# A change to a kernel

A Trainium2 kernel in Tile. Each change is traced through the code before it is run; then its result is given, and at the end why.

## The inputs

From the reference program:

~~~python
D_MODEL = 1024
BATCH = 1
SEQ = 2048
DEPTH = 1
D_INNER = 2 * D_MODEL
M_WIDTH = D_INNER // 2
M_HEADS = 4
M_DV = M_WIDTH // M_HEADS
M_DQK = M_DV // 2
M_QK = M_HEADS * M_DQK
M_CHUNK = 128
GATE_CAP = 15.0
S_WIDTH = D_INNER - M_WIDTH
S_HEADDIM = 64
S_HEADS = S_WIDTH // S_HEADDIM
S_GROUPS = 2
S_STATE = 128
S_CONV = 4
S_CHUNK = 128
S_CONV_CH = S_WIDTH + 2 * S_GROUPS * S_STATE
EPS = 1e-6
IN_SIZES = (M_QK, M_QK, M_WIDTH, M_HEADS, M_HEADS, M_WIDTH, M_WIDTH, S_WIDTH, S_CONV_CH, S_HEADS)
D_IN_PROJ = sum(IN_SIZES)
SPLIT_POINTS = tuple(int(p) for p in np.cumsum(IN_SIZES)[:-1])
kernel_name = "hymba_mlstm_ssd_parallel_heads"
_first_inputs = setup_inputs
~~~

The reference program's inputs, by name, type and shape:

~~~text
x: float32 [1, 2048, 1024]
norm_w: float32 [1, 1024]
w_in: float32 [1, 1024, 6680]
b_igate: float32 [1, 4]
b_fgate: float32 [1, 4]
conv_w: float32 [1, 1536, 4]
conv_b: float32 [1, 1536]
dt_bias: float32 [1, 16]
a_log: float32 [1, 16]
d_skip: float32 [1, 16]
mlstm_norm_w: float32 [1, 1024]
ssd_norm_w: float32 [1, 1024]
w_out: float32 [1, 2048, 1024]
final_norm_w: float32 [1024]
~~~

## The kernel

This version passes the check below. Parts that the changes do not touch are left out, as marked.

~~~python
import math
from contextlib import ExitStack
import concourse.bass as bass
import concourse.tile as tile
from concourse import mybir
from concourse._compat import with_exitstack
from concourse.masks import make_identity
F32 = mybir.dt.float32
F32R = mybir.dt.float32r
BF16 = mybir.dt.bfloat16
AF = mybir.ActivationFunctionType
ALU = mybir.AluOpType
PSUM = bass.MemoryType.PSUM
DRAM = bass.MemoryType.DRAM
P = 128
DM = 1024
KT = DM // P
SEQ = 2048
TB = 512
NTB = SEQ // TB
NCH = TB // P
NBLK = SEQ // P
SUP = 2 * TB
NSUP = SEQ // SUP
MH = 4
DV = 256
SH = 16
SG = 2
HPG = SH // SG
HD = 64
GW = HPG * HD
CAP = 15.0
EPS = 1e-6
OFF_Q, OFF_K, OFF_V, OFF_I, OFF_O, OFF_ZM, OFF_ZS, OFF_X, OFF_DT = (
    0, 512, 1024, 2048, 2056, 3080, 4104, 5128, 6664)
OFF_B = OFF_X + 1024
OFF_C = OFF_B + 256
NG = 24
NEG = -1.0e30
NV = DV + 2
QS = float(P) ** -0.5
LOG1P = [2.0 / (2 * i + 1) for i in range(8)]
PHASES = ["h0", "g0", "h1", "h2", "h3", "g1"]
RNAMES = ["R11", "R21", "T2", "T3", "T1", "R22", "T4"]
USE = ["L11", "L12", "S2", "S3", "S1", "S4", "L22"]
def bc(ap, n):
    return ap.unsqueeze(len(ap.shape)).broadcast_to(list(ap.shape) + [n])
def pair_cols(ph):
    n = int(ph[1])
    if ph[0] == "h":
        return [("oz", 0, OFF_O + n * DV, OFF_ZM + n * DV),
                ("oz", 1, OFF_O + n * DV + P, OFF_ZM + n * DV + P),
                ("raw", 2, OFF_V + n * DV, OFF_V + n * DV + P),
                ("raw", 0, OFF_Q + n * P, OFF_K + n * P)]
    return [("conv", 2, OFF_X + n * GW, OFF_X + n * GW + P),
            ("conv", 4, OFF_X + n * GW + 2 * P, OFF_X + n * GW + 3 * P),
            ("conv", 0, OFF_B + n * P, OFF_C + n * P),
            ("zs", 6, OFF_ZS + n * GW, OFF_ZS + n * GW + P),
            ("zs", 8, OFF_ZS + n * GW + 2 * P, OFF_ZS + n * GW + 3 * P)]
@with_exitstack
def hybrid_layer(ctx, tc, x, norm_w, w_in, b_igate, b_fgate, conv_w, conv_b, dt_bias,
# ... lines 62 to 66 left out
    dram = ctx.enter_context(tc.tile_pool(name="dram", bufs=1, space=DRAM))
    cst = ctx.enter_context(tc.tile_pool(name="cst", bufs=1))
    psp = ctx.enter_context(tc.tile_pool(name="psp", bufs=4, space=PSUM))
    psr = ctx.enter_context(tc.tile_pool(name="psr", bufs=4, space=PSUM))
    sml = ctx.enter_context(tc.tile_pool(name="sml", bufs=1))
    main = ctx.enter_context(tc.tile_pool(name="main", bufs=1))
    def pj_tile():
        return psp.tile([P, TB], F32, tag="pj", name="pj")
    def rc_tile():
        return psr.tile([P, TB], F32, tag="rc", name="rc")
    def mk(shape, tag, bufs, nm, dt=F32):
        small = shape[-1] < 128 and len(shape) < 4 and math.prod(shape[1:]) < 100
        return (sml if small else main).tile(shape, dt, tag=tag, name=nm, bufs=bufs)
    def ot(nm, n=1024):
        return mk([P, SUP + 16], "o", 4, nm)[:, 0:n]
    def wt_(nm):
        return mk([P, 1024], "w", 3, nm)
    def tt_(nm):
        return mk([P, 1024], "t", 1, nm)
    def r2(nm, n=512):
        return mk([P, n], "r2", 7, nm)
    def r1(nm, n=NV):
        return mk([P, 272], "r1", 5, nm)[:, 0:n]
    def r5(nm, n=P):
        return mk([P, n], "r5", 9, nm)
    ident = cst.tile([P, P], F32, name="ident")
    make_identity(nc, ident)
    ones = cst.tile([P, P], F32, name="ones")
    nc.vector.memset(ones, 1.0)
    tri = cst.tile([P, P], F32, name="tri")
    nc.gpsimd.affine_select(out=tri, in_=ones, pattern=[[1, P]], compare_op=ALU.is_ge,
                            fill=0.0, base=0, channel_multiplier=-1)
    maskneg = cst.tile([P, P], F32, name="maskneg")
    nc.vector.tensor_scalar(maskneg, tri, -NEG, NEG, op0=ALU.mult, op1=ALU.add)
    mhalf = cst.tile([P, 1], F32, name="mhalf")
    nc.vector.memset(mhalf, -0.5)
    lns = cst.tile([P, 16], F32, name="lns")[:, 0:1]
    nc.vector.memset(lns, math.log(QS))
    gbias = cst.tile([P, NG], F32, name="gbias")
    abc = cst.tile([P, SH], F32, name="abc")
    dcol = cst.tile([P, SG, HPG // 2], F32, name="dcol")
    cw = cst.tile([P, 12, 4], F32, name="cw")
    cb = cst.tile([P, 12], F32, name="cb")
    nwo = cst.tile([P, 16], F32, name="nwo")
    nwc = cst.tile([P, KT], F32, name="nwc")
    halo = cst.tile([P, 12, 3], F32, name="halo")
    nc.vector.memset(halo, 0.0)
    mcar = cst.tile([MH, 1], F32, name="mcar")
    nc.vector.memset(mcar, 0.0)
    def load_consts():
        nc.sync.dma_start(gbias[:, 0:4], b_igate[0].partition_broadcast(P))
        nc.sync.dma_start(gbias[:, 4:8], b_fgate[0].partition_broadcast(P))
        nc.sync.dma_start(gbias[:, 8:24], dt_bias[0].partition_broadcast(P))
        nc.sync.dma_start(abc, a_log[0].partition_broadcast(P))
        nc.scalar.activation(abc, abc, AF.Exp)
        nc.vector.tensor_scalar_mul(abc, abc, -1.0)
        for i in range(2):
            nc.sync.dma_start(dcol[i * HD:(i + 1) * HD],
                              d_skip[0].rearrange("(g r i) -> i g r", g=SG, i=2)[i].partition_broadcast(HD))
        nc.sync.dma_start(cw, conv_w[0].rearrange("(t p) k -> p t k", p=P))
        nc.sync.dma_start(cb, conv_b[0].rearrange("(t p) -> p t", p=P))
        nc.sync.dma_start(nwo[:, 0:8], mlstm_norm_w[0].rearrange("(t p) -> p t", p=P))
        nc.sync.dma_start(nwo[:, 8:16], ssd_norm_w[0].rearrange("(t p) -> p t", p=P))
        nc.sync.dma_start(nwc, norm_w[0].rearrange("(t p) -> p t", p=P))
        nc.vector.tensor_scalar_mul(cw, cw, 0.5)
        nc.vector.tensor_scalar_mul(cb, cb, 0.5)
        nc.vector.tensor_scalar_mul(nwo[:, 0:8], nwo[:, 0:8], 0.25 * float(DV) ** 0.5)
        nc.vector.tensor_scalar_mul(nwo[:, 8:16], nwo[:, 8:16], 0.5)
    hd = [[dram.tile([P, 6, SUP], F32, name=f"hd{s}_{h}") for h in range(MH)] for s in range(NSUP)]
    gd = [[dram.tile([P, 10, SUP], F32, name=f"gd{s}_{g}") for g in range(SG)] for s in range(NSUP)]
    mixd = [[dram.tile([P, 8, P], F32, name=f"mix{j}_{c}") for c in range(NBLK)] for j in range(2)]
    mrowd = [dram.tile([2, MH, TB], F32, name=f"mrow{b}") for b in range(NTB)]
    arowd = [dram.tile([NCH, SH, P], F32, name=f"arow{b}") for b in range(NTB)]
    sumd = {}
    ymd = [dram.tile([P, DM], F32, name=f"ym{c}") for c in range(NBLK)]
    S = {}
    clock = [0]
    due = []
    hsd = {o: dram.tile([P, 2, 4, TB], F32, name="hs" + o) for o in RNAMES}
    cd = [dram.tile([P, NV], F32, name=f"cd{h}") for h in range(MH)]
    hdd = [dram.tile([P, GW], F32, name=f"hdd{g}") for g in range(SG)]
    wsd = [{o: dram.tile([P, 2, 4, TB], F32, name=f"ws{j}{o}") for o in RNAMES} for j in range(2)]
    S = {}
    clock = [0]
    due = []
    def later(n, fn):
        due.append((clock[0] + n, fn))
    def tick(n=1):
        clock[0] += n
        for t, fn in list(due):
            if t <= clock[0]:
                due.remove((t, fn))
                fn()
    def lview(ops, names, hi, lo):
        for i, o in enumerate(names):
            ops[o] = tuple(t[:, i * 512:(i + 1) * 512].rearrange("p (k c) -> p k c", k=4) for t in (hi, lo))
    def split(nm, src, n, ops, names):
        if n == 1024:
            hi, lo = (mk([P, n], "lw", 6, nm + k, F32R) for k in "hl")
        else:
            hi, lo = (mk([P, n], "lh", 3, nm + k, F32R) for k in "hl")
        nc.scalar.copy(hi, src)
        nc.vector.tensor_sub(lo, src, hi.bitcast(F32))
        lview(ops, names, hi, lo)
    def left_sums(ops, a, b, save=None):
        s = wt_("ls")
        nc.vector.tensor_add(s[:, 0:512], b[:, 0:512], b[:, 512:])
        split("la", a, 1024, ops, ["L11", "L12"])
        nc.vector.tensor_sub(s[:, 512:], s[:, 0:512], a[:, 0:512])
        yield
        split("lb", s, 1024, ops, ["S1", "S2"])
        nc.vector.tensor_sub(a[:, 0:512], a[:, 0:512], b[:, 0:512])
        nc.vector.tensor_sub(a[:, 512:], a[:, 512:], s[:, 512:])
        if save is not None:
            nc.sync.dma_start(save[:, 0, :], s)
        split("lc", b[:, 512:], 512, ops, ["L22"])
        yield
        split("ld", a, 1024, ops, ["S3", "S4"])
        if save is not None:
            nc.sync.dma_start(save[:, 1, :], a)
        yield
    def left_w(ops, s, ca, cb_):
        def wcols(c, r0=0):
            return w_in[r0:, c:c + P].rearrange("(k p) c -> p k c", p=P)
        a = wt_("wa")
        nc.sync.dma_start(a.rearrange("p (k c) -> p k c", k=8), wcols(ca))
        if s == 0:
            b = wt_("wb")
            nc.sync.dma_start(b.rearrange("p (k c) -> p k c", k=8), wcols(cb_))
            yield
            d = sumd[ca] = dram.tile([P, 2, 1024], F32, name=f"sum{ca}")
            yield from left_sums(ops, a, b, d)
            return
        s12 = wt_("s12")
        nc.sync.dma_start(s12, sumd[ca][:, 0, :])
        s34 = wt_("s34")
        nc.sync.dma_start(s34, sumd[ca][:, 1, :])
        yield
        split("la", a, 1024, ops, ["L11", "L12"])
        yield
        split("lb", s12, 1024, ops, ["S1", "S2"])
        l22 = r2("l22")
        nc.sync.dma_start(l22.rearrange("p (k c) -> p k c", k=4), wcols(cb_, 512))
        yield
        split("ld", s34, 1024, ops, ["S3", "S4"])
        split("lc", l22, 512, ops, ["L22"])
        yield
    def left_mix(ops, j, c):
        t = [wt_("mx0"), wt_("mx1")]
        for i in range(2):
            nc.sync.dma_start(t[i].rearrange("p (k c) -> p k c", k=8), mixd[j][c + i])
        yield
        yield from left_sums(ops, *t)
    def product(ps, L, R, start):
        lh, ll = L
        rh, rl = R
        for k in range(4):
            for n, (l, r) in enumerate(((lh, rh), (lh, rl), (ll, rh))):
                nc.tensor.matmul(ps, lhsT=l[:, k, :], rhs=r[:, k, :], start=start and k + n == 0,
                                 stop=k == 3 and n == 2, skip_group_check=True)
    def strassen(L, R, oa, ob, copy):
        pa = pj_tile()
        product(pa, L["L11"], R["R11"], True)
        nc.scalar.copy(oa[0], pa)
        yield
        ps = pj_tile()
        product(ps, L["L12"], R["R21"], True)
        nc.vector.tensor_add(oa[0], ps, oa[0])
        yield
        product(pa, L["S2"], R["T2"], False)
        nc.scalar.copy(ob[0], pa)
        yield
        pd = pj_tile()
        product(pd, L["S3"], R["T3"], True)
        yield
        product(pa, L["S1"], R["T1"], False)
        nc.scalar.copy(ob[1], pa)
        nc.vector.tensor_add(ob[1], pd, ob[1])
        yield
        product(pa, L["S4"], R["R22"], False)
        copy(oa[1], pa)
        yield
        product(pd, L["L22"], R["T4"], False)
        nc.vector.tensor_add(ob[0], pd, ob[0])
    def halves(t, o=0):
        return t[:, o:o + TB], t[:, o + TB:o + SUP]
    def evac_copy(dst, ps):
        nc.scalar.copy(dst, ps)
    def pair(L, R, s, ph, kind, j):
        n = int(ph[1])
        if kind == "conv":
            a, b = ot("ca", SUP + 3), ot("cbt", SUP + 3)
            yield from strassen(L, R, halves(a, 3), halves(b, 3), evac_copy)
            for i, raw in enumerate((a, b)):
                t = (8 + 2 * i + n) if j == 0 else n * 4 + j - 2 + i
                nc.scalar.copy(raw[:, 0:3], halo[:, t, :])
                nc.scalar.copy(halo[:, t, :], raw[:, SUP:SUP + 3])
                dst = tt_("cd")
                nc.scalar.activation(dst, raw[:, 0:SUP], AF.Identity, scale=cw[:, t, 0:1],
                                     bias=cb[:, t:t + 1])
                for q in range(1, 4):
                    nc.vector.scalar_tensor_tensor(dst, raw[:, q:q + SUP], cw[:, t, q:q + 1], dst,
                                                   op0=ALU.mult, op1=ALU.add)
                nc.scalar.activation(raw[:, 0:SUP], dst, AF.Tanh)
                nc.vector.scalar_tensor_tensor(raw[:, 0:SUP], raw[:, 0:SUP], 1.0, dst, op0=ALU.add, op1=ALU.mult)
                nc.sync.dma_start(gd[s][n][:, j + i, :], raw[:, 0:SUP])
            yield
            return
        a, b = ot("oa"), ot("ob")
        if kind == "oz":
            def first(dst, ps):
                nc.scalar.activation(dst, ps, AF.Tanh, scale=0.5)
            yield from strassen(L, R, halves(a), halves(b), first)
            nc.scalar.activation(a[:, 0:TB], a[:, 0:TB], AF.Tanh, scale=0.5)
            t = tt_("tz")
            nc.scalar.activation(t, b, AF.Tanh, scale=0.5)
            nc.vector.scalar_tensor_tensor(b, a, 1.0, b, op0=ALU.add, op1=ALU.mult)
            nc.vector.scalar_tensor_tensor(b, t, 1.0, b, op0=ALU.add, op1=ALU.mult)
            nc.sync.dma_start(hd[s][n][:, 4 + j, :], b)
        elif kind == "raw":
            yield from strassen(L, R, halves(a), halves(b), evac_copy)
            nc.sync.dma_start(hd[s][n][:, j, :], a)
            nc.sync.dma_start(hd[s][n][:, j + 1, :], b)
        else:
            yield from strassen(L, R, halves(a), halves(b), evac_copy)
            for i, z in enumerate((a, b)):
                t = tt_("tz")
                nc.scalar.activation(t, z, AF.Tanh, scale=0.5)
                nc.vector.scalar_tensor_tensor(z, t, 1.0, z, op0=ALU.add, op1=ALU.mult)
                nc.sync.dma_start(gd[s][n][:, j + i, :], z)
        yield
    def out_pair(L, R, j, c):
        a, b = ot("oa"), ot("ob")
        yield from strassen(L, R, halves(a), halves(b), evac_copy)
        for i, t in enumerate((a, b)):
            ct = c + i
            xt = tt_("xr")
            nc.sync.dma_start(xt, x[ct * P:(ct + 1) * P, :] if j == 0 else ymd[ct])
            if j == 0:
                nc.gpsimd.tensor_add(t, t, xt)
                nc.sync.dma_start(ymd[ct], t)
                continue
            (nc.gpsimd if i == 0 else nc.vector).tensor_add(t, t, xt)
            sq = mk([P, 1], "fsq", 2, "fsq")
            nc.scalar.activation(xt, t, AF.Square, accum_out=sq)
            nc.gpsimd.tensor_scalar(sq, sq, 1.0 / DM, EPS, op0=ALU.mult, op1=ALU.add)
            nc.gpsimd.tensor_tensor(sq, sq, mhalf, op=ALU.pow)
            nc.vector.scalar_tensor_tensor(t, t, sq, S["fw"], op0=ALU.mult, op1=ALU.mult)
            nc.sync.dma_start(out[ct * P:(ct + 1) * P, :], t)
        yield
    def right_tile(o):
        return tuple(mk([P, 4, TB], o + k, 1, o + k, F32R) for k in "hl")
    def refill(o, d):
        rt = right_tile(o)
        for i in range(2):
            nc.sync.dma_start(rt[i].bitcast(F32), d[o][:, i])
        return rt
    def halves_out(src, dst):
        t = mk([P, 2, 512], "t", 1, "hl", F32R)
        nc.scalar.copy(t[:, 0, :], src)
        nc.vector.tensor_sub(t[:, 1, :], src, t[:, 0, :].bitcast(F32))
        dst(t.bitcast(F32))
    def tok_norm(r0, nwb, t):
        nc.sync.dma_start(t, x[r0:r0 + P, :])
        ss = mk([P, 1], "ss", 4, "ss")
        jk = mk([P, DM], "r2", 7, "jk", BF16)
        nc.scalar.activation(jk, t, AF.Square, accum_out=ss)
        nc.gpsimd.tensor_scalar(ss, ss, 1.0 / DM, EPS, op0=ALU.mult, op1=ALU.add)
        nc.gpsimd.tensor_tensor(ss, ss, mhalf, op=ALU.pow)
        if nwb is not None:
            nc.vector.scalar_tensor_tensor(t, t, ss, nwb, op0=ALU.mult, op1=ALU.mult)
        else:
            nc.scalar.activation(t, t, AF.Copy, scale=ss)
    def tok_turn(t):
        q = []
        for kh in range(2):
            ps = rc_tile()
            for k in range(4):
                nc.tensor.transpose(ps[:, k * P:(k + 1) * P], t[:, (kh * 4 + k) * P:(kh * 4 + k + 1) * P], ident)
            q.append(ps)
        return q
    def start_h():
        R = {o: right_tile(o) for o in RNAMES}
        nwb = wt_("nwb")
        nc.sync.dma_start(nwb, norm_w[0].partition_broadcast(P))
        xs = []
        def put(o, c, src):
            hi, lo = (t[:, :, c * P:(c + 1) * P] for t in R[o])
            v = src.rearrange("p (k c) -> p k c", k=4)
            nc.scalar.copy(hi, v)
            nc.vector.tensor_sub(lo, v, hi.bitcast(F32))
        for c in range(NCH):
            xs.append(ot("xs"))
            tok_norm(c * P, nwb, xs[c])
            q = tok_turn(xs[c])
            put("R11", c, q[0])
            put("R21", c, q[1])
        yield R
        for c in range(NCH):
            xt = tt_("xt") if c % 2 == 0 else mk([P, HPG, P], "e4", 1, "xt").rearrange("p a b -> p (a b)")
            tok_norm(TB + c * P, nwb, xt)
            q2 = tok_turn(xt)
            q1 = tok_turn(xs[c])
            t12, t1, t2 = r2("t12"), r2("t1"), r2("t2")
            nc.scalar.copy(t12, q2[0])
            nc.vector.tensor_sub(t1, t12, q1[0])
            nc.vector.tensor_sub(t2, q2[1], t1)
            put("T2", c, t2)
            nc.vector.tensor_sub(t12, q2[1], t12)
            put("T3", c, t12)
            put("T1", c, t1)
            put("R22", c, q2[1])
            nc.vector.tensor_sub(t2, q1[1], t2)
            put("T4", c, t2)
        yield R
    def sums_out(q, dst):
        def put(o, t):
            halves_out(t, lambda v: dst(o, v))
        put("R11", q[0, 0])
        yield
        nc.vector.tensor_sub(q[0, 0], q[0, 1], q[0, 0])
        put("T1", q[0, 0])
        yield
        nc.vector.tensor_sub(q[0, 1], q[1, 1], q[0, 1])
        put("T3", q[0, 1])
        yield
        nc.vector.tensor_sub(q[0, 0], q[1, 1], q[0, 0])
        put("T2", q[0, 0])
        yield
        put("R22", q[1, 1])
        yield
        put("R21", q[1, 0])
        yield
        nc.vector.tensor_sub(q[1, 0], q[1, 0], q[0, 0])
        put("T4", q[1, 0])
        yield
    def next_h():
        for c in range(NCH):
            d = slice(c * P, (c + 1) * P)
            e = mk([P, HPG, P], "e4", 1, "qe").rearrange("p a b -> p (a b)")
            q = {(0, 0): e[:, 0:TB], (1, 0): e[:, TB:]}
            for i in range(2):
                if i:
                    for kh in range(2):
                        q[kh, 1] = mk([P, 6, P], "g3", 2, "qg").rearrange("p a b -> p (a b)")[:, 0:TB]
                xt = tt_("xt")
                tok_norm(SUP + i * TB + c * P, None, xt)
                for _ in range(4):
                    yield
                ps = tok_turn(xt)
                for kh in range(2):
                    for k in range(4):
                        m = slice(k * P, (k + 1) * P)
                        nc.scalar.activation(q[kh, i][:, m], ps[kh][:, m], AF.Copy,
                                             scale=nwc[:, kh * 4 + k:kh * 4 + k + 1])
            yield
            def dst(o, v):
                for i in range(2):
                    nc.sync.dma_start(hsd[o][:, i, :, d], v[:, i, :].rearrange("p (k c) -> p k c", k=4))
            yield from sums_out(q, dst)
    def next_w():
        for j in range(2):
            for k in range(4):
                e = mk([P, HPG, P], "e4", 1, "we").rearrange("p a b -> p (a b)")
                q = {(0, 0): e[:, 0:TB], (1, 0): e[:, TB:]}
                for b in range(2):
                    q[b, 1] = mk([P, 6, P], "g3", 2, "wg").rearrange("p a b -> p (a b)")[:, 0:TB]
                for a in range(2):
                    r = j * 8 + a * 4 + k
                    for b in range(2):
                        u = q[a, b]
                        nc.sync.dma_start(u, w_out[r * P:(r + 1) * P, b * TB:(b + 1) * TB])
                        nc.scalar.activation(u, u, AF.Copy, scale=nwo[:, r:r + 1])
                yield
                def dst(o, v):
                    nc.sync.dma_start(wsd[j][o][:, :, k, :], v)
                yield from sums_out(q, dst)
    def gates_mm(s, R):
        wg = r2("wg", 4 * 4 * NG)
        wv = wg.rearrange("p (o k c) -> p o k c", o=4, k=4)
        for o in range(2):
            for c0, w, o0 in ((OFF_I, 8, 0), (OFF_DT, SH, 8)):
                nc.sync.dma_start(wv[:, o, :, o0:o0 + w],
                                  w_in[o * 512:(o + 1) * 512, c0:c0 + w].rearrange("(k p) c -> p k c", p=P))
        nc.vector.tensor_add(wv[:, 2], wv[:, 0], wv[:, 1])
        nc.vector.tensor_scalar_mul(wv[:, 3], wv[:, 0], -1.0)
        wh = mk([P, 1024], "t", 1, "wgs", F32R) if s else mk([P, 6, P], "g3", 2, "wgs", F32R).rearrange("p a b -> p (a b)")
        hi, lo = wh[:, 0:16 * NG], wh[:, 16 * NG:32 * NG]
        nc.scalar.copy(hi, wg)
        nc.vector.tensor_sub(lo, wg, hi.bitcast(F32))
        hv, lv = (t.rearrange("p (o k c) -> p o k c", o=4, k=4) for t in (hi, lo))
        for i, jobs in enumerate((((0, "R11"), (1, "R21")), ((2, "R22"), (3, "T3")))):
            ps = rc_tile()
            for n, (o, r) in enumerate(jobs):
                rh, rl = R[r]
                for k in range(4):
                    p = ps[0:NG, :]
                    nc.tensor.matmul(p, lhsT=hv[:, o, k, :], rhs=rh[:, k, :], start=n == 0 and k == 0, stop=False)
                    nc.tensor.matmul(p, lhsT=hv[:, o, k, :], rhs=rl[:, k, :], start=False, stop=False)
                    nc.tensor.matmul(p, lhsT=lv[:, o, k, :], rhs=rh[:, k, :], start=False, stop=n == 1 and k == 3)
            g = r2("graw") if s else mk([P, 6, P], "g3", 2, "graw").rearrange("p a b -> p (a b)")[:, 0:TB]
            nc.scalar.copy(g[0:NG, :], ps[0:NG, :])
            S["graw", 2 * s + i] = g
            yield
    def gates(b):
        def gt(nm):
            return r5(nm, NCH * 20)
        g24 = S.pop(("graw", b))
        ps = rc_tile()
        for c in range(NCH):
            nc.tensor.transpose(ps[:, c * NG:(c + 1) * NG], g24[0:NG, c * P:(c + 1) * P], ident[0:NG, 0:NG])
        graw = r5("graw2", NCH * NG)
        gv = graw.rearrange("p (c n) -> p c n", n=NG)
        nc.vector.tensor_tensor(gv, ps[:, 0:NCH * NG].rearrange("p (c n) -> p c n", n=NG),
                                gbias.unsqueeze(1).broadcast_to([P, NCH, NG]), op=ALU.add)
        yf, th, e, z = gt("y"), gt("th"), gt("ge"), gt("gz")
        li = mk([P, NCH, MH], "li", 2, "li")
        y = yf.rearrange("p (c n) -> p c n", n=20)
        thv = th[:, 0:NCH * 8].rearrange("p (c n) -> p c n", n=8)
        nc.scalar.activation(thv, gv[:, :, 0:8], AF.Tanh, scale=1.0 / CAP)
        nc.vector.tensor_scalar_mul(li, thv[:, :, 0:4], CAP)
# ... lines 488 to 499 left out
        nc.vector.scalar_tensor_tensor(pl, pl, LOG1P[0], z, op0=ALU.add, op1=ALU.mult)
        sp = mk([P, NCH, 20], "sp", 4, "sp")
        nc.vector.scalar_tensor_tensor(sp.rearrange("p c n -> p (c n)"), yf, 0.0, pl,
                                       op0=ALU.max, op1=ALU.add)
# ... lines 504 to 506 left out
        nc.vector.tensor_mul(cs[:, :, 4:20], sp[:, :, 4:20],
                             abc.unsqueeze(1).broadcast_to([P, NCH, SH]))
        yield
        ps = rc_tile()
        n = NCH * 20
        nc.tensor.matmul(ps[:, 0:n], lhsT=tri, rhs=csf, start=True, stop=True)
        nc.tensor.matmul(ps[:, 128:128 + n], lhsT=ones, rhs=csf, start=True, stop=True)
        cum = mk([P, NCH, 20], "cum", 4, "cum")
        nc.vector.tensor_copy(cum.rearrange("p c n -> p (c n)"), ps[:, 0:n])
        totf = gt("tot")
# ... lines 517 to 519 left out
        ps = rc_tile()
        for c in range(NCH):
            nc.tensor.transpose(ps[0:SH, c * P:(c + 1) * P], cum[:, c, 4:20], ident)
        aT = r2("aT")[0:SH, :]
        nc.vector.tensor_copy(aT, ps[0:SH, :])
        nc.sync.dma_start(arowd[b].rearrange("c h l -> h c l"), aT.rearrange("h (c l) -> h c l", l=P))
        rows = []
        for src in (lambda c: cs[:, c, 0:4], lambda c: li[:, c, :], lambda c: cum[:, c, 0:4]):
            ps = rc_tile()
            for c in range(NCH):
                nc.tensor.transpose(ps[0:MH, c * P:(c + 1) * P], src(c), ident)
            t = r2("grow")[0:MH, :]
            nc.vector.tensor_copy(t, ps[0:MH, :])
            rows.append(t)
        yield
        lfT, liT, bT = rows
        mp = mk([MH, NCH], "mp", 1, "mp")
        nc.vector.tensor_copy(mp[:, 0:1], mcar)
        nc.vector.tensor_tensor_scan(lfT, lfT, liT, mcar, op0=ALU.add, op1=ALU.max)
# ... lines 539 to 563 left out
    def rec_head(s, h):
        seq = [(2 * s + i, c) for i in range(2) for c in range(NCH)]
        L = {}
        def load(n):
            b, c = seq[n]
            o = (b % 2) * TB + c * P
            t = r2("hin").rearrange("p (a l) -> p a l", a=4)
            nc.sync.dma_start(t, hd[s][h][:, 0:4, o:o + P])
            nmi = r1("nmi", 2 * P).rearrange("p (a l) -> p a l", a=2)
            nc.sync.dma_start(nmi, mrowd[b][:, h, c * P:(c + 1) * P].partition_broadcast(P))
            L["in", n] = (t, nmi)
        def scores(n):
            b, c = seq[n]
            G = S["g", b]
            t, nmi = L["in", n]
            E = r5("E")
# ... lines 580 to 599 left out
        def memory(n):
            b, c = seq[n]
            G = S["g", b]
            st, kw, vt, qp = L.pop(("s", n))
            t, nmi = L.pop(("in", n))
            C = S.get("C")
# ... lines 606 to 611 left out
            if C is None:
                C = S["C"] = mk([P, NV + 14], "C", 1, "C")[:, 0:NV]
# ... lines 614 to 631 left out
        def turn(n):
            b, c = seq[n]
            mx, g = L.pop(("m", n))
            ps = rc_tile()
            for i in range(2):
                nc.tensor.transpose(ps[:, i * P:(i + 1) * P], mx[:, i * P:(i + 1) * P], ident)
            nc.vector.tensor_mul(g, ps[:, 0:2 * P].rearrange("p (a l) -> p a l", a=2), g)
            nc.sync.dma_start(mixd[0][b * NCH + c][:, 2 * h:2 * h + 2, :], g)
        load(0)
        S["C"] = None
        if s:
            C = S["C"] = mk([P, NV + 14], "C", 1, "C")[:, 0:NV]
# ... lines 644 to 658 left out
    def rec_group(s, g):
        seq = [(2 * s + i, c) for i in range(2) for c in range(NCH)]
        hs = slice(g * HPG, (g + 1) * HPG)
        ws = slice(4 + g * HPG, 4 + (g + 1) * HPG)
        v3 = "p (r e) -> p r e"
        L = {}
        def load(n):
            b, c = seq[n]
            o = (b % 2) * TB + c * P
            t = mk([P, 6, P], "g3", 2, "gin")
            nc.sync.dma_start(t, gd[s][g][:, 0:6, o:o + P])
            L["in", n] = t
        def decay(n):
            b, c = seq[n]
            G = S["g", b]
            E = mk([P, HPG, P], "e4", 1, "E")
# ... lines 675 to 684 left out
        def tokens(n):
            b, c = seq[n]
            G = S["g", b]
# ... lines 688 to 704 left out
            E = L["E", n][0]
            nc.vector.tensor_mul(E, E, cbm.unsqueeze(1).broadcast_to([P, HPG, P]))
            L["a", n] = (bt, xdt, xw)
        def states(n):
            b, c = seq[n]
            G = S["g", b]
# ... lines 711 to 713 left out
            H = S.get("H")
# ... lines 715 to 729 left out
            if H is None:
                H = S["H"] = mk([P, GW], "H", 1, "H")
                nc.vector.tensor_copy(H, sps)
            else:
                nc.gpsimd.tensor_tensor(H.rearrange(v3, e=HD), H.rearrange(v3, e=HD),
                                        bc(G["cdec"][:, c, hs], HD), op=ALU.mult)
                nc.vector.tensor_add(H, H, sps)
            L["y", n] = y
        def outs(n):
# ... lines 739 to 742 left out
            yps = rc_tile()
            for r in range(HPG):
                o = (r % 2) * HD
                nc.tensor.matmul(yps[o:o + HD, (r // 2) * P:(r // 2 + 1) * P],
                                 lhsT=xdt[:, r * HD:(r + 1) * HD], rhs=E[:, r, :],
                                 start=True, stop=True, tile_position=(0, o))
            z = r2("z").rearrange("p (a l) -> p a l", a=4)
            o = (b % 2) * TB + c * P
            nc.sync.dma_start(z, gd[s][g][:, 6:10, o:o + P])
            nc.vector.tensor_add(y, yps.rearrange("p (a l) -> p a l", l=P), y)
# ... lines 753 to 758 left out
        def norm(n):
            q, y = L.pop(("q", n))
            ps = rc_tile()
            nc.tensor.matmul(ps[:, 0:1], lhsT=q, rhs=ones[:, 0:1], start=True, stop=True)
            r = mk([P, 1], "rn", 3, "r")
            nc.vector.tensor_scalar(r, ps[:, 0:1], 0.25 / GW, EPS, op0=ALU.mult, op1=ALU.add)
            nc.gpsimd.tensor_tensor(r, r, mhalf, op=ALU.pow)
            dg = r5("dg")
            nc.scalar.activation(dg, ident, AF.Copy, scale=r)
            L["r", n] = (dg, y)
        def spread(n):
            b, c = seq[n]
            dg, y = L.pop(("r", n))
            ps = rc_tile()
            nc.tensor.matmul(ps[:, 0:P], lhsT=ones, rhs=dg, start=True, stop=True)
            nc.vector.tensor_tensor(y, ps[:, 0:P].unsqueeze(1).broadcast_to([P, 4, P]), y, op=ALU.mult)
            nc.sync.dma_start(mixd[1][b * NCH + c][:, 4 * g:4 * g + 4, :], y)
        load(0)
        decay(0)
        S["H"] = None
        if s:
            H = S["H"] = mk([P, GW], "H", 1, "H")
            nc.sync.dma_start(H, hdd[g])
        yield
        tokens(0)
        load(1)
        yield
        for n in range(len(seq)):
            states(n)
            if s == 0 and n + 1 == len(seq):
                nc.sync.dma_start(hdd[g], S["H"])
            yield
            outs(n)
            later(3, lambda n=n: norm(n))
            later(5, lambda n=n: spread(n))
            if n + 1 < len(seq):
                decay(n + 1)
                yield
                tokens(n + 1)
                if n + 2 < len(seq):
                    load(n + 2)
            yield
    def rec(s, ph):
        return rec_head(s, int(ph[1])) if ph[0] == "h" else rec_group(s, int(ph[1]))
    NREC = {"h": 10, "g": 25}
    class Weave:
        def __init__(self):
            self.g, self.n, self.done, self.i, self.total = None, 0, 0, 0, 1
        def set(self, g, n, total):
            self.finish()
            self.g, self.n, self.done, self.i, self.total = g, n, 0, 0, total
        def to(self):
            self.i += 1
            i = max(0, self.i - 3)
            while self.g is not None and self.done < self.n and self.done * (self.total - 3) < i * self.n:
                next(self.g, None)
                self.done += 1
        def finish(self):
            if self.g is not None:
                for _ in self.g:
                    pass
            self.g = None
    wv = Weave()
    load_consts()
    jobs = [dict(s=s, ph=ph, pc=pc) for s in range(NSUP) for ph in PHASES for pc in pair_cols(ph)]
    jobs += [dict(j=j, c=c) for j in range(2) for c in range(0, NBLK, 2)]
    for n, jb in enumerate(jobs):
        jb["stage"] = jb["s"] if "s" in jb else 2 + jb["j"]
        jb["L"] = {}
        last = n + 1 == len(jobs)
        jb["new"] = n == 0 or jobs[n - 1]["stage"] != jb["stage"]
        if "s" in jb:
            jb["left"] = left_w(jb["L"], jb["s"], *jb["pc"][2:])
        else:
            jb["left"] = left_mix(jb["L"], jb["j"], jb["c"])
    refs = [None, hsd, wsd[0], wsd[1]]
    Rs = [dict() for _ in refs]
    def begin(n):
        if n >= len(jobs):
            return
        jb = jobs[n]
        R = Rs[jb["stage"]]
        if "s" in jb:
            kind, j = jb["pc"][0:2]
            jb["gen"] = pair(jb["L"], R, jb["s"], jb["ph"], kind, j)
        else:
            jb["gen"] = out_pair(jb["L"], R, jb["j"], jb["c"])
    def left(n):
        if n < len(jobs):
            next(jobs[n]["left"], None)
    first = start_h()
    left(0)
    Rs[0].update(next(first))
    left(0)
    left(0)
    left(0)
    begin(0)
    next(jobs[0]["gen"])
    left(1)
    bg = []
    plan = {}
    def step(n, o):
        jb = jobs[n]
        if n + 1 < len(jobs) and jobs[n + 1]["new"]:
            st = jobs[n + 1]["stage"]
            Rs[st][o] = refill(o, refs[st])
        tick()
        for t in [k for k in plan if k <= clock[0]]:
            for g in plan.pop(t):
                next(g, None)
        wv.to()
    def at(off, g):
        plan.setdefault(clock[0] + off, []).append(g)
    for n, jb in enumerate(jobs):
        g = jb["gen"]
        if jb["new"] and "s" in jb:
            s = jb["s"]
            gm = gates_mm(s, Rs[s])
            next(gm)
            at(3 if s else 6, gm)
            S["gq", s] = [gates(2 * s), gates(2 * s + 1)]
            for off in (2, 7, 9, 11, 13):
                at(off, S["gq", s][0])
            for off in (15, 19, 21, 23, 25):
                at(off, S["gq", s][1])
        if n == 0:
            next(g)
            step(n, "R21")
            Rs[0].update(next(first))
        else:
            next(g)
            step(n, "R21")
        next(g)
        left(n + 1)
        step(n, "T2")
        next(g)
        step(n, "T3")
        next(g)
        left(n + 1)
        step(n, "T1")
        if n + 1 < len(jobs):
            begin(n + 1)
            next(jobs[n + 1]["gen"])
            left(n + 2)
            step(n + 1, "R11")
        next(g)
        left(n + 1)
        step(n, "R22")
        next(g)
        step(n, "T4")
        next(g, None)
        if "s" in jb and (n + 1 == len(jobs) or jobs[n + 1].get("ph") != jb["ph"]):
            nxt = [k for k in jobs[n + 1:] if k.get("ph") == jobs[n + 1].get("ph") and k["stage"] == jobs[n + 1]["stage"]]
            wv.set(rec(jb["s"], jb["ph"]), NREC[jb["ph"][0]], 7 * len(nxt))
            if jb["ph"] == "h1":
                bgq = next_w() if jb["s"] else next_h()
                total = 64 if jb["s"] else 68
                for i in range(total):
                    at(3 + i * 82 // total, bgq)
        if jb["stage"] == 2 and n + 1 < len(jobs) and jobs[n + 1]["stage"] == 3:
            wv.finish()
            for k in range(8):
                tick()
            fw = mk([P, HPG, P], "e4", 1, "fw").rearrange("p a b -> p (a b)")
            nc.sync.dma_start(fw, final_norm_w.partition_broadcast(P))
            S["fw"] = fw
_INS = ['x', 'norm_w', 'w_in', 'b_igate', 'b_fgate', 'conv_w', 'conv_b', 'dt_bias', 'a_log',
        'd_skip', 'mlstm_norm_w', 'ssd_norm_w', 'w_out', 'final_norm_w']
def kernel(**inputs):
# ... lines 928 to 932 left out
    for name in _INS:
        a = np.ascontiguousarray(inputs[name])
        arrays[f"in_{name}"] = a
        args.append(nc.dram_tensor(f"in_{name}", a.shape, mybir.dt.from_np(a.dtype),
                                   kind="ExternalInput").ap())
    args.append(nc.dram_tensor("out_0", (1, SEQ, DM), F32, kind="ExternalOutput").ap())
    with tile.TileContext(nc) as tc:
        hybrid_layer(tc, *args)
    r = run_bass_kernel_spmd(nc, [arrays], core_ids=[0])
    return r.results[0]["out_0"]
~~~

## The check

Each version is built for the chip and then run in the instruction-level simulator with its race detector on. The run must end, and the outputs must be finite and agree with the reference within bounds. A version can fail by a data race, a semaphore race, a deadlock, NaN or inf, wrong values, a read of memory that it has not written, or a refusal by the build. The simulator fills memory that was never written with NaN and refuses most reads of bytes that still belong to an earlier tile. Tile gives a tile its slot at its first write; tiles of one tag take their slots in the order in which the code first writes them, while other ready work may be reordered; a deadlock over slots is found when the kernel is built.

## Change 1, to the kernel above

~~~diff
--- before.py
+++ after.py
@@ -80,7 +80,7 @@
     def ot(nm, n=1024):
         return mk([P, SUP + 16], "o", 4, nm)[:, 0:n]
     def wt_(nm):
-        return mk([P, 1024], "w", 3, nm)
+        return mk([P, 1024], "w", 4, nm)
     def tt_(nm):
         return mk([P, 1024], "t", 1, nm)
     def r2(nm, n=512):
@@ -157,37 +157,41 @@
             if t <= clock[0]:
                 due.remove((t, fn))
                 fn()
-    def lview(ops, names, hi, lo):
-        for i, o in enumerate(names):
-            ops[o] = tuple(t[:, i * 512:(i + 1) * 512].rearrange("p (k c) -> p k c", k=4) for t in (hi, lo))
-    def split(nm, src, n, ops, names):
-        if n == 1024:
-            hi, lo = (mk([P, n], "lw", 6, nm + k, F32R) for k in "hl")
-        else:
-            hi, lo = (mk([P, n], "lh", 3, nm + k, F32R) for k in "hl")
-        nc.scalar.copy(hi, src)
-        nc.vector.tensor_sub(lo, src, hi.bitcast(F32))
-        lview(ops, names, hi, lo)
+    def split(ops, o, src):
+        hi, lo = (mk([P, 4, P], "lr", 10, o + k, F32R) for k in "hl")
+        v = src.rearrange("p (k c) -> p k c", k=4)
+        nc.scalar.copy(hi, v)
+        nc.vector.tensor_sub(lo, v, hi.bitcast(F32))
+        ops[o] = (hi, lo)
     def left_sums(ops, a, b, save=None):
+        lo, up = slice(0, 512), slice(512, 1024)
+        split(ops, "L11", a[:, lo])
+        yield
+        split(ops, "L12", a[:, up])
+        yield
         s = wt_("ls")
-        nc.vector.tensor_add(s[:, 0:512], b[:, 0:512], b[:, 512:])
-        split("la", a, 1024, ops, ["L11", "L12"])
-        nc.vector.tensor_sub(s[:, 512:], s[:, 0:512], a[:, 0:512])
-        yield
-        split("lb", s, 1024, ops, ["S1", "S2"])
-        nc.vector.tensor_sub(a[:, 0:512], a[:, 0:512], b[:, 0:512])
-        nc.vector.tensor_sub(a[:, 512:], a[:, 512:], s[:, 512:])
+        nc.vector.tensor_add(s[:, lo], b[:, lo], b[:, up])
+        nc.vector.tensor_sub(s[:, up], s[:, lo], a[:, lo])
+        split(ops, "S2", s[:, up])
+        yield
+        nc.vector.tensor_sub(a[:, lo], a[:, lo], b[:, lo])
+        split(ops, "S3", a[:, lo])
+        yield
+        split(ops, "S1", s[:, lo])
         if save is not None:
             nc.sync.dma_start(save[:, 0, :], s)
-        split("lc", b[:, 512:], 512, ops, ["L22"])
-        yield
-        split("ld", a, 1024, ops, ["S3", "S4"])
+        yield
+        nc.vector.tensor_sub(a[:, up], a[:, up], s[:, up])
+        split(ops, "S4", a[:, up])
         if save is not None:
             nc.sync.dma_start(save[:, 1, :], a)
+        yield
+        split(ops, "L22", b[:, up])
         yield
     def left_w(ops, s, ca, cb_):
         def wcols(c, r0=0):
             return w_in[r0:, c:c + P].rearrange("(k p) c -> p k c", p=P)
+        lo, up = slice(0, 512), slice(512, 1024)
         a = wt_("wa")
         nc.sync.dma_start(a.rearrange("p (k c) -> p k c", k=8), wcols(ca))
         if s == 0:
@@ -202,14 +206,21 @@
         s34 = wt_("s34")
         nc.sync.dma_start(s34, sumd[ca][:, 1, :])
         yield
-        split("la", a, 1024, ops, ["L11", "L12"])
-        yield
-        split("lb", s12, 1024, ops, ["S1", "S2"])
+        split(ops, "L11", a[:, lo])
+        yield
+        split(ops, "L12", a[:, up])
+        yield
+        split(ops, "S2", s12[:, up])
+        yield
+        split(ops, "S3", s34[:, lo])
         l22 = r2("l22")
         nc.sync.dma_start(l22.rearrange("p (k c) -> p k c", k=4), wcols(cb_, 512))
         yield
-        split("ld", s34, 1024, ops, ["S3", "S4"])
-        split("lc", l22, 512, ops, ["L22"])
+        split(ops, "S1", s12[:, lo])
+        yield
+        split(ops, "S4", s34[:, up])
+        yield
+        split(ops, "L22", l22)
         yield
     def left_mix(ops, j, c):
         t = [wt_("mx0"), wt_("mx1")]
@@ -322,12 +333,14 @@
             nc.sync.dma_start(rt[i].bitcast(F32), d[o][:, i])
         return rt
     def halves_out(src, dst):
-        t = mk([P, 2, 512], "t", 1, "hl", F32R)
-        nc.scalar.copy(t[:, 0, :], src)
-        nc.vector.tensor_sub(t[:, 1, :], src, t[:, 0, :].bitcast(F32))
-        dst(t.bitcast(F32))
+        hi, lo = (mk([P, 512], "hq", 3, "hq" + k, F32R) for k in "hl")
+        nc.scalar.copy(hi, src)
+        dst(0, hi.bitcast(F32))
+        nc.vector.tensor_sub(lo, src, hi.bitcast(F32))
+        dst(1, lo.bitcast(F32))
     def tok_norm(r0, nwb, t):
-        nc.sync.dma_start(t, x[r0:r0 + P, :])
+        if r0 is not None:
+            nc.sync.dma_start(t, x[r0:r0 + P, :])
         ss = mk([P, 1], "ss", 4, "ss")
         jk = mk([P, DM], "r2", 7, "jk", BF16)
         nc.scalar.activation(jk, t, AF.Square, accum_out=ss)
@@ -347,25 +360,33 @@
         return q
     def start_h():
         R = {o: right_tile(o) for o in RNAMES}
+        xs = [ot("xs") for _ in range(NCH)]
+        xt = [tt_("xt") if c % 2 == 0 else mk([P, HPG, P], "e4", 1, "xt").rearrange("p a b -> p (a b)")
+              for c in range(2)]
         nwb = wt_("nwb")
-        nc.sync.dma_start(nwb, norm_w[0].partition_broadcast(P))
-        xs = []
+        for c in range(NCH):
+            nc.sync.dma_start(xs[c], x[c * P:(c + 1) * P, :])
+            if c == 0:
+                nc.sync.dma_start(nwb, norm_w[0].partition_broadcast(P))
+        yield R
+        for c in range(2):
+            nc.sync.dma_start(xt[c], x[TB + c * P:TB + (c + 1) * P, :])
         def put(o, c, src):
             hi, lo = (t[:, :, c * P:(c + 1) * P] for t in R[o])
             v = src.rearrange("p (k c) -> p k c", k=4)
             nc.scalar.copy(hi, v)
             nc.vector.tensor_sub(lo, v, hi.bitcast(F32))
         for c in range(NCH):
-            xs.append(ot("xs"))
-            tok_norm(c * P, nwb, xs[c])
+            tok_norm(None, nwb, xs[c])
             q = tok_turn(xs[c])
             put("R11", c, q[0])
             put("R21", c, q[1])
-        yield R
         for c in range(NCH):
-            xt = tt_("xt") if c % 2 == 0 else mk([P, HPG, P], "e4", 1, "xt").rearrange("p a b -> p (a b)")
-            tok_norm(TB + c * P, nwb, xt)
-            q2 = tok_turn(xt)
+            if c >= 2:
+                xt.append(tt_("xt") if c % 2 == 0 else mk([P, HPG, P], "e4", 1, "xt").rearrange("p a b -> p (a b)"))
+                nc.sync.dma_start(xt[c], x[TB + c * P:TB + (c + 1) * P, :])
+            tok_norm(None, nwb, xt[c])
+            q2 = tok_turn(xt[c])
             q1 = tok_turn(xs[c])
             t12, t1, t2 = r2("t12"), r2("t1"), r2("t2")
             nc.scalar.copy(t12, q2[0])
@@ -378,10 +399,10 @@
             put("R22", c, q2[1])
             nc.vector.tensor_sub(t2, q1[1], t2)
             put("T4", c, t2)
-        yield R
+            yield R
     def sums_out(q, dst):
         def put(o, t):
-            halves_out(t, lambda v: dst(o, v))
+            halves_out(t, lambda i, v: dst(o, i, v))
         put("R11", q[0, 0])
         yield
         nc.vector.tensor_sub(q[0, 0], q[0, 1], q[0, 0])
@@ -420,9 +441,8 @@
                         nc.scalar.activation(q[kh, i][:, m], ps[kh][:, m], AF.Copy,
                                              scale=nwc[:, kh * 4 + k:kh * 4 + k + 1])
             yield
-            def dst(o, v):
-                for i in range(2):
-                    nc.sync.dma_start(hsd[o][:, i, :, d], v[:, i, :].rearrange("p (k c) -> p k c", k=4))
+            def dst(o, i, v):
+                nc.sync.dma_start(hsd[o][:, i, :, d], v.rearrange("p (k c) -> p k c", k=4))
             yield from sums_out(q, dst)
     def next_w():
         for j in range(2):
@@ -438,8 +458,8 @@
                         nc.sync.dma_start(u, w_out[r * P:(r + 1) * P, b * TB:(b + 1) * TB])
                         nc.scalar.activation(u, u, AF.Copy, scale=nwo[:, r:r + 1])
                 yield
-                def dst(o, v):
-                    nc.sync.dma_start(wsd[j][o][:, :, k, :], v)
+                def dst(o, i, v):
+                    nc.sync.dma_start(wsd[j][o][:, i, k, :], v)
                 yield from sums_out(q, dst)
     def gates_mm(s, R):
         wg = r2("wg", 4 * 4 * NG)
@@ -819,7 +839,6 @@
                     pass
             self.g = None
     wv = Weave()
-    load_consts()
     jobs = [dict(s=s, ph=ph, pc=pc) for s in range(NSUP) for ph in PHASES for pc in pair_cols(ph)]
     jobs += [dict(j=j, c=c) for j in range(2) for c in range(0, NBLK, 2)]
     for n, jb in enumerate(jobs):
@@ -843,22 +862,21 @@
             jb["gen"] = pair(jb["L"], R, jb["s"], jb["ph"], kind, j)
         else:
             jb["gen"] = out_pair(jb["L"], R, jb["j"], jb["c"])
-    def left(n):
+    SEQ7 = ["R21", "T2", "T3", "T1", None, "R22", "T4"]
+    order = [0]
+    for n in range(len(jobs)):
+        order += [n, n, n, n] + ([n + 1] if n + 1 < len(jobs) else []) + [n, n]
+    ahead = [0]
+    def left():
+        if ahead[0] < len(order):
+            next(jobs[order[ahead[0]]]["left"])
+            ahead[0] += 1
+    def load(n):
         if n < len(jobs):
-            next(jobs[n]["left"], None)
-    first = start_h()
-    left(0)
-    Rs[0].update(next(first))
-    left(0)
-    left(0)
-    left(0)
-    begin(0)
-    next(jobs[0]["gen"])
-    left(1)
-    bg = []
+            next(jobs[n]["left"])
     plan = {}
     def step(n, o):
-        jb = jobs[n]
+        left()
         if n + 1 < len(jobs) and jobs[n + 1]["new"]:
             st = jobs[n + 1]["stage"]
             Rs[st][o] = refill(o, refs[st])
@@ -869,47 +887,59 @@
         wv.to()
     def at(off, g):
         plan.setdefault(clock[0] + off, []).append(g)
+    first = start_h()
+    Rs[0].update(next(first))
+    load(0)
+    gm0 = gates_mm(0, Rs[0])
+    load_consts()
+    next(first)
+    left()
+    left()
+    begin(0)
+    next(jobs[0]["gen"])
+    next(first)
+    left()
+    load(1)
     for n, jb in enumerate(jobs):
         g = jb["gen"]
         if jb["new"] and "s" in jb:
             s = jb["s"]
-            gm = gates_mm(s, Rs[s])
-            next(gm)
+            gm = gates_mm(s, Rs[s]) if s else gm0
+            if s:
+                next(gm)
             at(3 if s else 6, gm)
             S["gq", s] = [gates(2 * s), gates(2 * s + 1)]
             for off in (2, 7, 9, 11, 13):
                 at(off, S["gq", s][0])
             for off in (15, 19, 21, 23, 25):
                 at(off, S["gq", s][1])
+        next(g)
         if n == 0:
-            next(g)
-            step(n, "R21")
-            Rs[0].update(next(first))
-        else:
-            next(g)
-            step(n, "R21")
+            next(first)
+            next(gm0)
+            next(first)
+            left()
+            left()
+        step(n, "R21")
         next(g)
-        left(n + 1)
         step(n, "T2")
         next(g)
         step(n, "T3")
         next(g)
-        left(n + 1)
         step(n, "T1")
         if n + 1 < len(jobs):
             begin(n + 1)
             next(jobs[n + 1]["gen"])
-            left(n + 2)
+            load(n + 2)
             step(n + 1, "R11")
         next(g)
-        left(n + 1)
         step(n, "R22")
         next(g)
         step(n, "T4")
         next(g, None)
         if "s" in jb and (n + 1 == len(jobs) or jobs[n + 1].get("ph") != jb["ph"]):
             nxt = [k for k in jobs[n + 1:] if k.get("ph") == jobs[n + 1].get("ph") and k["stage"] == jobs[n + 1]["stage"]]
-            wv.set(rec(jb["s"], jb["ph"]), NREC[jb["ph"][0]], 7 * len(nxt))
+            wv.set(rec(jb["s"], jb["ph"]), NREC[jb["ph"][0]], 7 * len(nxt) if "s" in jobs[n + 1] else 42)
             if jb["ph"] == "h1":
                 bgq = next_w() if jb["s"] else next_h()
                 total = 64 if jb["s"] else 68
~~~

### Trace

1. The diff in order.
 - `wt_`: tag "w" goes from 3 to 4 buffers of [128,1024] F32.
 - `lview`/`split`: tags "lw" (6 × 4 KiB) and "lh" (3 × 2 KiB) are replaced by "lr" (10 × 2 KiB), one hi/lo pair per operand.
 - `left_sums`, `left_w`: seven single-operand stages after the load stage.
 - `halves_out`, `dst`: tag "hq" (3 × 2 KiB) takes over from one "t" tile, with one DMA per half.
 - `tok_norm`, `start_h`: input DMAs come early, and there are five yields instead of two.
 - `load_consts` moves after `load(0)`.
 - Driver: `order`, `ahead`, `left()` and `load(n)` replace `left(n)`; `step` calls `left()`; `gm0` is created in the prelude.
 - `wv.set` gets a total of 42 before the output stage.

2. Space per partition. "w" adds 4 KiB, "lw"+"lh" give back 30 KiB, "lr" takes 20 KiB and "hq" takes 6 KiB. The net is 4 − 30 + 20 + 6 = 0, so there is no growth.

3. Does `next(jobs[...]["left"])`, now without a default, run out? In `order`, job 0 appears 1 + 4 + 2 = 7 times, and a later job appears once as `n + 1` plus 4 plus 2, also 7. One `load` comes first. With s == 0 the generator yields once after loading `b` and then for L11, L12, S2, S3, S1, S4 and L22: 8 in all. The s == 1 branch and `left_mix` also yield 8 times. No StopIteration arises.

4. Which stage does each `left()` call run? By index in `order`: 0 L11(0), 1 L12(0), 2 S2(0), 3 S3(0), 4 S1(0), 5 L11(1), 6 S4(0), 7 L22(0), 8 L12(1), 9 S2(1), 10 S3(1), 11 S1(1), 12 L11(2). The prelude calls it three times (indices 0 to 2). The `n == 0` block calls it twice (3, 4). Then `step` gives R21: 5, T2: 6, T3: 7, T1: 8, R11: 9, R22: 10, T4: 11, and job 1's R21: 12.

5. Does the "lr" ring hold? Ten tiles are five operands. L11(1) is sixth and takes the slots of L11(0), whose product was issued in the prelude. S4(0) follows L12(0)'s product, L22(0) follows S2(0)'s, L12(1) follows S3(0)'s, S2(1) follows S1(0)'s and S3(1) follows L11(1)'s. S1(1) comes after S4(0)'s product and L11(2) after L22(0)'s. Each reused pair has its reader earlier in the code, so the ring itself closes.

6. Does `start_h` supply its operands in time? The five `next(first)` calls give: loads; R11/R21 for all four c plus the second loop's c = 0; c = 1; c = 2; c = 3. Product R11 runs after the second call and R21 after the third. T2, T3, T1, R22 and T4 are used after the fifth. The first `next(gm0)` comes after R11 and R21 are complete and reads only those. The DMA fills each `xs[c]` before `tok_norm(None, ...)` reads it. Job 0's `oa` needs an "o" slot; `xs[0]` is last read in the c = 0 turn, which precedes the first product's copy. This closes.

7. Tag "w" at the start. First writes in code order: `nwb`, `wa`(0), `wb`(0), `ls`(0) in stage S2(0), then `load(1)` with `wa`(1) and `wb`(1). Is `wa`(1) stuck behind `nwb`, whose last reader (c = 3) is written later? The c = 2 and c = 3 work depends on `nwb`, on `xt` and on other tags, not on `wa`(1). It is ready work that can go ahead, and `nwb` then frees. L11(1) needs only `wa`(1). S4(0) follows it in "lr" order and frees `wa`(0) and `ls`(0) after their saves; `wb`(1) enters, and L22(0) frees `wb`(0). This start completes.

8. Tag "w" next. After `step(n, "T1")` with n = 0 the code runs `begin(1)`, `next(jobs[1]["gen"])`, `load(n + 2)`, then `step(n + 1, "R11")`. So `load(2)` executes `a = wt_("wa")` and `b = wt_("wb")` with their DMAs before index 9, S2(1). The tile `s = wt_("ls")` of job 1 is created and first written only in S2(1), by `nc.vector.tensor_add(s[:, lo], b[:, lo], b[:, up])`. First-write order is therefore `wa`(1), `wb`(1), `wa`(2), `wb`(2), `ls`(1).

9. Can any of the four earlier tiles free before `ls`(1) is written?
 - `wa`(1): read by `nc.vector.tensor_sub(s[:, up], s[:, lo], a[:, lo])`, then updated and read in S3 and S4, where `a[:, up]` subtracts `s[:, up]`. All need `ls`(1).
 - `wb`(1): an input of the very add that first writes `ls`(1), and read again by S3 and L22.
 - `wa`(2): its readers begin with L11(2), index 12. Its last ones need `ls`(2), which is later in the same tag's order.
 - `wb`(2): read first by the add into `ls`(2).
 
 `nwb`, `wa`(0), `wb`(0) and `ls`(0) have all gone, but their four slots are exactly those now held. `ls`(1) is a fifth live tile in four slots.

10. Could `ls`(1) overtake `wa`(2) and `wb`(2)? Tiles of one tag are first written in code order, and the two DMAs into job 2's tiles depend on nothing but slots and `w_in`. They take the slots freed by job 0, so reordering other work does not help.

11. Does this agree with the passing count of 3? There, `left(n + 1)` ran twice before `left(n + 2)`, so `ls`(1) was written and its splits traced before the next load. At that load only stage "ld", which reads `wa`(1), remained, so one tile plus two new ones made three. The new stage order moves the load ahead of `ls`, and one more buffer does not cover it.

12. Remaining places. With s == 1 three "w" tiles are loaded per job, but the build is stuck long before. "hq" halves are each written and then sent by their own DMA under the same name. The partly omitted bodies (among them `decay`, `memory`, `outs`) use no printed "w" tile and cannot free one.

13. Forecast. The cycle in steps 8 to 10 is met in the first job's second half, on every schedule: `ls`(1) waits for a slot, and each holder waits for `ls`(1) or for a later tile of the same tag. It should show as a slot deadlock when the kernel is built, before any value or race can matter.

Verdict before the run: it deadlocks (chance of passing: 4 in 100).

### Result

The version deadlocked.

~~~text
DeadlockException: Deadlock detected!
Tile ls_717 (needed by I-718, InstTensorTensor from kernel.py::173) is waiting for a slot of tag 'w' of pool 'main' (bufs=4); all of that tag's slots are held by wa_444, wa_713, wb_446, wb_715.
If the tiles on a line above must be live at the same time, raise bufs= for their tag or give some of them another tag.
  line 969, in kernel: with tile.TileContext(nc) as tc:
~~~

## Trying a fix

Steps 8 to 10 of the trace found this fault. The message's `ls_717` is `ls`(1), and the holders are job 1's `wa_444` and `wb_446` and job 2's `wa_713` and `wb_715`, which fill bufs=4. The load of job 2 has to follow S2(1).

~~~diff
--- before.py
+++ after.py
@@ -931,6 +931,6 @@
             begin(n + 1)
             next(jobs[n + 1]["gen"])
+            step(n + 1, "R11")
             load(n + 2)
-            step(n + 1, "R11")
         next(g)
         step(n, "R22")
~~~

The R11 step runs S2(n + 1), so `ls` is first written before the next load. The next `wa` takes the fourth slot, and the next `wb` waits for S4 and L22, which need neither new tile. L11(n + 2) still comes later, at R21. With s == 1, `s34` waits for work of the job before it, which does not need `s34`. No space is added. The remaining risk is a different fault, in the early start or in tag "r2", hidden until now. Chance of passing: 77 in 100.

The patched version passed the check.

The passing run confirms the new order and shows no second fault; it was not on a chip. The patch cures the fault for the check and keeps the seven stages and the fourth buffer. It gives up one step of each later job's early load; the prelude's `load(1)` already follows S2(0). "The load of job 2 has to follow S2(1)" is too strong: with only `wb`(2) moved behind `ls`(1), four slots would also do. "Waits for S4 and L22, which need neither new tile" is also inexact: `wb`(2) needs only one free slot, and `ls`(1) gives it up after its save, the S1 split and the subtraction in S4, so L22 is not needed. The "lr" tiles of S4(1) and L22(1) come after those of L11(2), which reads the new `wa`(2); that tile already has its slot, so no cycle follows.

## Why change 1 failed

The rule comes from the stated check: tiles of one tag are first written in code order. Unless it gets another tag or the tag gets enough buffers, a temporary that all the current holders need must therefore come before a prefetch that would take the last slot and cannot free it before that temporary is written. In the earlier kernel, `left(n + 1)` ran twice before `left(n + 2)`, so `ls` was already written when the next job's tiles were loaded.

On a chip. The build stops while the instructions are being ordered, so no program exists and nothing reaches a chip.

The trace in hindsight. Steps 8 to 10 decided it, and they hold. Recounted: `order` gives each job 7 `left()` calls, which with one load make the generator's 8 yields; index 9 is S2(1); space nets to 4 − 30 + 20 + 6 = 0 KiB. Step 12's remark on the bodies partly left out rests on unseen lines, but the message lists only `wa` and `wb` tiles as holders. The failing version was never run, so its own result settles neither the "lr" ring nor the `start_h` timing. The patched version keeps both as the change wrote them and passed the check, which bears out steps 5 and 6 with the load moved.

To carry over. When a change splits a generator's stages more finely or moves a prefetch, list that tag's first writes in the new code order and check whether the prefetched tiles take slots ahead of a temporary that the current holders still need. One more buffer helps only if the recounted live tiles fit.
